# A change to a kernel

A Trainium2 kernel in raw Bass. Each change is traced through the code before it is run; then its result is given, and at the end why.

## The inputs

From the reference program:

~~~python
D_MODEL = 2048
BATCH = 1
SEQ = 256
DEPTH = 1
DEC_BATCH = 8
DEC_SEQ = 1
PAST_LEN = 2048
PAGE_SIZE = 128
HEAD_DIM = 64
N_HEADS_A = 16
N_KV_A = 2
G_A = N_HEADS_A // N_KV_A
N_HEADS_B = 16
D_A = N_HEADS_A * HEAD_DIM
D_B = N_HEADS_B * HEAD_DIM
D_MIX = D_A + D_B
D_IN = D_A + 2 * N_KV_A * HEAD_DIM + 3 * D_B
WINDOW_A = 128
DILATIONS = ((128, 1), (512, 4), (2048, 16))
WINDOW_B_MAX = 2048
ROT_DIM = HEAD_DIM // 4
ROPE_THETA = 500000.0
D_FF = 5632
CONV_W = 3
BLOCK = 128
EPS = 1e-6
NEG = -1e30
kernel_name = 'hymba_swa_sink_dilated_convffn_step'
_drawn_inputs = setup_inputs
def setup_inputs(seed: int = 0) -> dict:
    key = jax.random.key(seed)
    ks = jax.random.split(key, 24)
    def nrm(k, shape, scale):
        return jax.random.normal(k, shape, jnp.float32) * scale
    na = min(WINDOW_A, PAST_LEN)
    nbf = min(WINDOW_B_MAX, PAST_LEN)
    return {
        'x_prompt': nrm(ks[0], (BATCH, SEQ, D_MODEL), 1.0),
        'x_sample': nrm(ks[1], (DEC_BATCH, DEC_SEQ, D_MODEL), 1.0),
        'cache_a_k': nrm(ks[2], (DEPTH, DEC_BATCH, na, N_KV_A, HEAD_DIM), 1.0),
        'cache_a_v': nrm(ks[3], (DEPTH, DEC_BATCH, na, N_KV_A, HEAD_DIM), 1.0),
        'cache_b_k': nrm(ks[4], (DEPTH, DEC_BATCH, nbf, N_HEADS_B, HEAD_DIM), 1.0),
        'cache_b_v': nrm(ks[5], (DEPTH, DEC_BATCH, nbf, N_HEADS_B, HEAD_DIM), 1.0),
        'state_conv': nrm(ks[6], (DEPTH, DEC_BATCH, CONV_W - 1, D_FF), 1.0),
        'w_in': nrm(ks[7], (DEPTH, D_MODEL, D_IN), D_MODEL ** -0.5),
        'w_out': nrm(ks[8], (DEPTH, D_MIX, D_MODEL), D_MIX ** -0.5),
        'attn_sinks': nrm(ks[9], (DEPTH, N_KV_A, G_A), 0.5),
        'g_out_a': 1.0 + nrm(ks[10], (DEPTH, D_A), 0.05),
        'g_out_b': 1.0 + nrm(ks[11], (DEPTH, D_B), 0.05),
        'g_pre_mix': 1.0 + nrm(ks[12], (DEPTH, D_MODEL), 0.05),
        'g_post_mix': 1.0 + nrm(ks[13], (DEPTH, D_MODEL), 0.05),
        'g_pre_ffn': 1.0 + nrm(ks[14], (DEPTH, D_MODEL), 0.05),
        'g_post_ffn': 1.0 + nrm(ks[15], (DEPTH, D_MODEL), 0.05),
        'w_gate': nrm(ks[16], (DEPTH, D_MODEL, D_FF), D_MODEL ** -0.5),
        'w_up': nrm(ks[17], (DEPTH, D_MODEL, D_FF), D_MODEL ** -0.5),
        'conv_w': nrm(ks[18], (DEPTH, CONV_W, D_FF), CONV_W ** -0.5),
        'conv_b': nrm(ks[19], (DEPTH, D_FF), 0.02),
        'w_down': nrm(ks[20], (DEPTH, D_FF, D_MODEL), D_FF ** -0.5),
    }
def setup_inputs(seed=0):
    import zlib
    import numpy as np
    out = dict(_drawn_inputs(seed))
    spreads = {}
    factors = {'attn_sinks': 4.401, 'conv_b': 4.979}
    for name, (base, spread) in spreads.items():
        noise = np.random.default_rng([zlib.crc32(name.encode()), seed]).standard_normal(out[name].shape)
        drawn = base * np.exp(spread * noise) if base else spread * noise
        out[name] = __import__('jax').numpy.asarray(drawn.astype(out[name].dtype))
    for name, factor in factors.items():
        out[name] = (out[name] * factor).astype(out[name].dtype)
    return out
~~~

## The kernel

This version passes the check below. Parts that the changes do not touch are left out, as marked.

~~~python
from contextlib import ExitStack
import numpy as np
import concourse.bass as bass
from concourse import mybir
F32 = mybir.dt.float32
F32R = mybir.dt.float32r
ALU = mybir.AluOpType
ACT = mybir.ActivationFunctionType
AX = mybir.AxisListType
P = 128
D_MODEL, D_FF = 2048, 5632
HD, H_A, KV_A, H_B = 64, 16, 2, 16
SEQ, NDEC, PAST = 256, 8, 2048
TOK = SEQ + NDEC
# ... lines 15 to 18 left out
NEG = 1e30
MT = D_MODEL // P
OT = 8
FT = D_FF // P
CH = 1024
RING = 4
G_IN = 17
G_OUT = D_MODEL // 256
G_FF = D_FF // 256
N_IN, N_OUTA, N_OUTB, N_GU, N_DOWN = G_IN * 4, G_OUT * 2, G_OUT * 2, G_FF * 8, 2 * FT
# ... lines 29 to 35 stand in the diff
B_OUTB = STEPS
B_GU = B_OUTB + N_OUTB
B_DOWN = B_GU + N_GU
KEYS_B = 320
KB = KEYS_B + 1
KA = WINDOW_A + 1
KSPLIT_B = ((0, 128), (128, 256), (256, KB))
KSPLIT_A = ((0, 65), (65, KA))
C_GPM, C_GQM, C_GPF, C_GQF = 0, 16, 32, 48
C_GOUT = 64
C_CW = 80
# ... lines 47 to 51 left out
T_MA, T_MB, T_COS, T_SIN, T_MD = 0, 384, 768, 768 + TOK, 768 + 2 * TOK
N_TAB = T_MD + KB
# ... lines 54 to 59 left out
GROUPS = groups_in()
GI = {(kind, t): gi for gi, (kind, t, _) in enumerate(GROUPS)}
def q_group(T):
    return GI[("qB", T)] if T < 4 else GI[("qA", T - 4)]
def group_end(gi):
    return 4 * (gi + 1) if gi < G_IN else N_IN + 2 * (gi - G_IN + 1)
# ... lines 66 to 82 stand in the diff
    "aload": [63],
    "A": [57, 58, 59, 60, 61, 62, 63, 64, 65, 66, 67, 68, 69, 70, 71, 72],
    "aS": [70],
    "aT": [71],
    "aR": [74],
# ... lines 88 to 92 left out
def make_plan():
    plan = {n: [] for n in range(-1, N_ATT + 1)}
    add = lambda n, *s: plan[n].append(s)
    for gi in range(G_IN):
        add(4 * gi + 4, "evac", gi)
    for g in range(G_OUT):
        add(N_IN + 2 * g + 2, "evac", G_IN + g)
    add(2, "ss")
# ... lines 101 to 108 stand in the diff
            add(s0 + STEP["T"][t], "T", t, a)
# ... lines 110 to 122 stand in the diff
        add(STEP["W0"][j], "W", 0, j)
    add(STEP["ND0"][0], "ND", 0)
    add(53, "vtr", 4)
    add(54, "vdec")
    add(STEP["aload"][0], "aload")
# ... lines 128 to 142 left out
    return plan
PLAN = make_plan()
ORDER = {}
for _n in sorted(PLAN):
# ... lines 147 to 153 stand in the diff
    return MISC.index((kind,) + args)
class Line:
    def __init__(self, eng, sem):
        self.eng, self.sem, self.n, self.at = eng, sem, 0, 0
    def do(self, ins):
        ins.then_inc(self.sem, 1)
        self.n += 1
        return self.n
    def need(self, n):
        self.eng.wait_ge(self.sem, self.at + n)
    def step(self, ins):
        self.need(self.do(ins))
    def loop(self, i, per):
        self.at, self.start, self.per = i * per, self.n, per
    def end(self, trips):
        assert self.n - self.start == self.per
        self.at = 0
# ... lines 171 to 177 stand in the diff
            return ctx.enter_context(nc.semaphore(name))
        def sb(name, shape, dt=F32, into=ctx):
            return into.enter_context(nc.sbuf_tensor(name, shape, dt))
        xT = sb("xT", [P, MT, TOK])
# ... lines 182 to 185 left out
        ident = sb("ident", [P, P])
        ones = sb("ones", [P, P])
        eps = sb("eps", [P, 1])
        rB = sb("rB", [P, TOK])
# ... lines 190 to 196 left out
        with ExitStack() as att:
            def sa(name, shape, dt=F32):
                return sb(name, shape, dt, att)
            tab = sa("tab", [P, N_TAB])
            oBh = sa("oBh", [P, OT, TOK], F32R)
            oBl = sa("oBl", [P, OT, TOK], F32R)
            qs = sa("qs", [P, 2, 2, TOK])
            ks = sa("ks", [P, 2, 2, TOK])
# ... lines 205 to 212 stand in the diff
            vnA = sa("vnA", [P, 2, P])
            onat = sa("onat", [P, 2, OT * P])
            Sm = sa("Sm", [P, 2, 384])
            PT = sa("PT", [P, 2, 384])
            r1 = sa("r1", [P, 2, TOK])
            sh = sa("sh", [P, 2, TOK])
            junk = sh[:, :, 0:256]
# ... lines 220 to 228 stand in the diff
                KtA = sb("KtA", [P, NDEC, KA], F32, a2)
                VtA = sb("VtA", [65, 2, NDEC, P], F32, a2)
                aSc = sb("aSc", [65, 256], F32, a2)
# ... lines 232 to 241 stand in the diff
            gl = sb("gl", [P, FT, TOK], F32R, ffn)
            U = sb("U", [P, 2, NU], F32, ffn)
            cv = sb("cv", [P, 2, NU - 2], F32, ffn)
            ge = sb("ge", [P, 2, TOK], F32, ffn)
# ... lines 246 to 249 left out
        U_dec = U[:, :, SEQ + 2:NU].rearrange("p k (s c) -> p k s c", c=3)
        def per_head(c):
            return small[:, c:c + 16].rearrange("p (t b a) -> p t b a", t=2, b=2)
        mn, ll, es, rl = (per_head(c) for c in (0, 16, 32, 48))
# ... lines 254 to 260 stand in the diff
        x_landed = [sem(f"x_landed{c}") for c in range(4)]
        gains_landed, par_landed = sem("gains_landed"), sem("par_landed")
        tab_landed = sem("tab_landed")
# ... lines 264 to 266 left out
        weights_used = sem("weights_used")
# ... lines 268 to 271 left out
        evac_done = sem("evac_done")
        misc_ready = sem("misc_ready")
        misc_free = sem("misc_free")
# ... lines 275 to 280 left out
        o_taken = sem("o_taken")
        sinkarg_ready = sem("sinkarg_ready")
        sinkexp_ready = sem("sinkexp_ready")
# ... lines 284 to 294 stand in the diff
        od_sq = sem("od_sq")
# ... lines 296 to 302 stand in the diff
        x1_ready, h2h_ready, h2l_ready = sem("x1_ready"), sem("h2h_ready"), sem("h2l_ready")
        sum_ready = sem("sum_ready")
        rB_ready = sem("rB_ready")
# ... lines 306 to 315 left out
        dve_line, act_line, pool_line = sem("dve_line"), sem("act_line"), sem("pool_line")
# ... lines 317 to 322 left out
        def _(sp):
            def load(c, src):
                n, slot, _ = c
# ... lines 326 to 366 stand in the diff
            for c in range(1, 4):
                sp.dma_start(xT[:, 4 * c:4 * c + 4], d["x"][:, 4 * c:4 * c + 4]).then_inc(x_landed[c], 16)
                load(chunk(0, 0, 4, c), d["w_in"][GROUPS[0][2], c])
            sp.dma_start(par[:, C_CW:], d["par"][:, C_CW:]).then_inc(par_landed, 16)
            sp.dma_start(ident[:], d["ident"]).then_inc(tab_landed, 16)
# ... lines 372 to 379 stand in the diff
            with sp.Fori(0, G_FF) as i:
                for j in range(4):
                    load(chunk(B_GU, i, 8, j), d["w_gate"][i * 4 + j])
# ... lines 383 to 387 left out
            for jj in (0, 1, 5, 2, 3, 6, 4, 7):
                sp.wait_ge(out_ready[jj], 1)
                sp.dma_start(d["out_y"][:, 2 * jj:2 * jj + 2], yT[:, 2 * jj:2 * jj + 2]).then_inc(stored, 16)
            sp.wait_ge(stored, 16 * (MT // 2))
        @block.scalar
        def _(act):
            line = Line(act, act_line)
            def split(c):
# ... lines 396 to 399 left out
                nc.scalar.copy(wh[:, slot], raw[:, slot]).then_inc(hi_ready, 1)
            def free_misc(ins):
                ins.then_inc(misc_free, 1)
            def stage(kind, *a):
                if kind == "ss":
                    act.wait_ge(misc_ready, misc(kind, *a) + 1)
                    act.wait_ge(const_ready, 1)
                    free_misc(nc.scalar.activation(rms[:], ps[:, B_M, 0:TOK], ACT.Sqrt, bias=eps[:], scale=1.0 / D_MODEL))
                elif kind == "vtr":
                    T, = a
                    act.wait_ge(misc_ready, misc(kind, *a) + 1)
                    if 2 <= T < 4:
                        act.wait_ge(pv_ready, number("V", T - 2, 3))
                    if T == 4:
                        nc.scalar.copy(vnA[:], ps[:, B_M, 0:256].rearrange("p (b c) -> p b c", b=2)).then_inc(misc_free, 1)
                    else:
                        nc.scalar.copy(vn[:, T % 2], ps[:, B_M].rearrange("p (b c) -> p b c", b=2)).then_inc(misc_free, 1)
# ... lines 417 to 431 stand in the diff
                    p = n % 2
                    act.wait_ge(masked_ready, n)
                    line.do(nc.scalar.activation(Sm[:, p, 0:P], Sm[:, p, 0:P], ACT.Exp, scale=-1.0,
                                                 bias=mn[:, T % 2, 0, h:h + 1], accum_out=ll[:, T % 2, 0, h:h + 1]))
                    nc.scalar.activation(Sm[:, p, P:384], Sm[:, p, P:384], ACT.Exp, scale=-1.0,
                                         bias=mn[:, T % 2, 1, h:h + 1],
                                         accum_out=ll[:, T % 2, 1, h:h + 1]).then_inc(exp_ready, 1)
                elif kind == "T":
# ... lines 440 to 443 left out
                    nc.scalar.copy(PT[:, n % 2], ps[:, B_T, 0:384]).then_inc(pt_copied, 1)
# ... lines 445 to 448 left out
                elif kind == "aS":
                    act.wait_ge(misc_ready, misc(kind, *a) + 1)
                    line.do(nc.scalar.copy(aSc[0:65, 0:128], ps[0:65, B_M, 0:128]))
                    nc.scalar.copy(aSc[0:64, 128:256], ps[0:64, B_M, 128:256]).then_inc(misc_free, 1)
                elif kind == "aT":
                    act.wait_ge(a_min, 1)
                    nc.scalar.activation(aP[:], ps[:, B_M, 0:KA], ACT.Exp, scale=-1.0, bias=amn,
                                         accum_out=al).then_inc(misc_free, 1)
                    nc.scalar.activation(aes, aes, ACT.Exp).then_inc(a_exp, 1)
                elif kind == "aR":
# ... lines 459 to 480 stand in the diff
                    for b in range(2):
                        for c in range(2):
                            k = line.do(nc.scalar.activation(
# ... lines 484 to 489 left out
                    nc.scalar.activation(rm2, ss2, ACT.Sqrt, bias=eps[:], scale=1.0 / (OT * P)).then_inc(norm_a, 1)
                elif kind == "W":
                    X, j = a
                    act.wait_ge(misc_ready, misc(kind, *a) + 1)
                    dst = oBh[:, j, 0:SEQ] if X == 0 else hh[:, j, 0:SEQ]
                    nc.scalar.activation(dst, ps[:, B_M, 0:SEQ], ACT.Copy,
                                         scale=par[:, C_GOUT + 8 * X + j:C_GOUT + 8 * X + j + 1]).then_inc(oh_ready, 1)
                elif kind == "ND":
                    X, = a
                    act.wait_ge(od_sum, X + 1)
                    nc.scalar.activation(rd[:, 1], rd[:, 0], ACT.Sqrt, bias=eps[:], scale=1.0 / (OT * P)).then_inc(norm_a, 1)
                    act.wait_ge(od_gained, X + 1)
                    dst = oBh[:, :, SEQ:TOK] if X == 0 else hh[:, 0:OT, SEQ:TOK]
                    nc.scalar.copy(dst, od[:, 3]).then_inc(oh_ready, 1)
# ... lines 504 to 506 left out
            for j in range(MT):
                if j % 4 == 0:
                    act.wait_ge(x_landed[j // 4], 16)
                nc.scalar.activation(hh[:, j], xT[:, j], ACT.Copy,
                                     scale=par[:, C_GPM + j:C_GPM + j + 1]).then_inc(xh_ready, 1)
# ... lines 512 to 540 left out
            for jj in range(MT // 2):
                act.wait_ge(x1_ready, jj + 1)
                for j in (2 * jj, 2 * jj + 1):
                    nc.scalar.activation(hh[:, j], xT[:, j], ACT.Copy,
                                         scale=par[:, C_GPF + j:C_GPF + j + 1]).then_inc(h2h_ready, 1)
            def ffn_gate(i, first):
# ... lines 547 to 554 left out
                if first:
                    act.wait_ge(sum_ready, 2)
                    nc.scalar.activation(rms[:], ps[:, B_M, 0:TOK], ACT.Sqrt, bias=eps[:],
                                         scale=1.0 / D_MODEL).then_inc(norm_a, 1)
                act.wait_ge(u_ready, i + 1)
                for k in range(2):
                    nc.scalar.activation(cv[:, k], U[:, k, 0:NU - 2], ACT.Identity,
                                         scale=par[:, bass.ds(i * 2 + (C_CW + k), 1)],
# ... lines 563 to 592 left out
            nc.scalar.activation(rms[:], ps[:, 4, 0:TOK], ACT.Sqrt, bias=eps[:], scale=1.0 / D_MODEL).then_inc(norm_a, 1)
        @block.vector
        def _(dve):
# ... lines 596 to 601 left out
            def wide(x, n=2):
                return x.unsqueeze(1).to_broadcast([x.shape[0], n, x.shape[1]])
# ... lines 604 to 609 left out
            def evac(gi):
                dve.wait_ge(weights_used, group_end(gi))
                b = 2 * (gi % 2)
                src = ps[:, b:b + 2, 0:TOK]
                if gi >= G_IN:
                    g = gi - G_IN
                    V.tensor_copy(yT[:, 2 * g:2 * g + 2], src).then_inc(evac_done, 1)
                    return
                kind, t, _ = GROUPS[gi]
# ... lines 619 to 625 stand in the diff
                    line.do(V.tensor_copy(kdup[0:64, 1], kA[64:128]))
                    V.tensor_copy(kdup[64:128, 1], kA[64:128]).then_inc(evac_done, 1)
# ... lines 628 to 634 stand in the diff
                    line.step(rotate(qs[:, t % 2], src, 2, -SCALE))
                    kv = t // 2
                    for half in range(2):
# ... lines 638 to 641 left out
                        if half == 0:
                            line.do(ins)
                        else:
                            ins.then_inc(evac_done, 1)
# ... lines 646 to 660 stand in the diff
                elif kind == "ss":
                    dve.wait_ge(misc_free, misc(kind, *a) + 1)
                    dve.wait_ge(misc_ready, misc(kind, *a) + 1)
                    dve.wait_ge(tab_landed, 32)
                    dve.wait_ge(par_landed, 16)
                    line.do(V.tensor_scalar(sinkn, par[:, C_SINK:C_SINK + H_A + 1], -1.0, None, ALU.mult))
# ... lines 667 to 674 stand in the diff
                    p = n % 2
                    dve.wait_ge(scores_ready, n)
                    if n > 2:
# ... lines 678 to 685 left out
                    V.tensor_tensor_reduce(
                        out=Sm[:, p, P:384], in0=ps[:, B_S, P:384], in1=tab[:, m + P:m + 384], scale=1.0, scalar=init,
                        op0=ALU.add, op1=ALU.min, accum_out=mn[:, T % 2, 1, h:h + 1]).then_inc(masked_ready, 1)
                elif kind == "L":
# ... lines 690 to 692 left out
                    V.tensor_tensor(es[:, T % 2], mn[:, T % 2], wide(sk), ALU.add).then_inc(sinkarg_ready, 1)
                elif kind == "O":
# ... lines 695 to 697 left out
                    if T >= 4:
                        dve.wait_ge(misc_ready, misc("W", 0, 2 * (T - 4) + 1) + 1)
# ... lines 700 to 704 left out
                    for b in range(2):
                        ins = V.tensor_tensor(
# ... lines 707 to 713 left out
                elif kind == "aT":
                    dve.wait_ge(misc_ready, misc(kind, *a) + 1)
# ... lines 716 to 721 left out
                    V.tensor_scalar(aP[:], aP[:], ari, None, ALU.mult).then_inc(a_p, 1)
                elif kind == "aV":
                    dve.wait_ge(misc_ready, misc(kind, *a) + 1)
                    o = ps[:, B_M, 0:P].rearrange("p (s h) -> p s h", h=H_A)
                    for kv in range(2):
                        for half in range(2):
# ... lines 728 to 730 left out
                            if (kv, half) == (1, 1):
                                ins.then_inc(misc_free, 1)
                            else:
# ... lines 734 to 751 stand in the diff
                    V.tensor_scalar(bP[:], bP[:], bri, None, ALU.mult).then_inc(b_p, 1)
                elif kind == "N":
                    X, = a
                    dve.wait_ge(norm_a, 2 * X + 1)
# ... lines 756 to 762 left out
                elif kind == "W":
                    X, j = a
                    dve.wait_ge(oh_ready, number_oh(kind, *a))
                    hi = oBh[:, j, 0:SEQ] if X == 0 else hh[:, j, 0:SEQ]
                    lo = oBl[:, j, 0:SEQ] if X == 0 else hh[:, OT + j, 0:SEQ]
                    V.scalar_tensor_tensor(lo, ps[:, B_M, 0:SEQ], par[:, C_GOUT + 8 * X + j:C_GOUT + 8 * X + j + 1],
                                           hi.bitcast(F32), ALU.mult, ALU.subtract).then_inc(misc_free, 1)
# ... lines 770 to 776 stand in the diff
                    dve.wait_ge(misc_ready, misc(kind, *a) + 1)
                    V.tensor_reduce(rd[:, 0], ps[:, B_M, 0:OT * NDEC].rearrange("p (j s) -> p s j", s=NDEC),
                                    AX.X, ALU.add).then_inc(od_sum, 1)
                    dve.wait_ge(norm_a, 2 * X + 2)
# ... lines 781 to 783 left out
                    V.tensor_tensor(od[:, 3], od[:, 2], g, ALU.mult).then_inc(od_gained, 1)
                    dve.wait_ge(oh_ready, number_oh(kind, *a))
                    dve.wait_ge(od_gained, X + 1)
                    hi = oBh[:, :, SEQ:TOK] if X == 0 else hh[:, 0:OT, SEQ:TOK]
                    lo = oBl[:, :, SEQ:TOK] if X == 0 else hh[:, OT:2 * OT, SEQ:TOK]
                    V.tensor_tensor(lo, od[:, 3], hi.bitcast(F32), ALU.subtract).then_inc(misc_free, 1)
# ... lines 790 to 792 left out
            for j in range(MT):
                dve.wait_ge(xh_ready, j + 1)
                V.scalar_tensor_tensor(hl[:, j], xT[:, j], par[:, C_GPM + j:C_GPM + j + 1],
                                       hh[:, j].bitcast(F32), ALU.mult, ALU.subtract).then_inc(xl_ready, 1)
# ... lines 797 to 831 left out
            def ffn(i, first):
# ... lines 833 to 846 left out
                for tap in (1, 2):
                    for k in range(2):
                        ins = V.scalar_tensor_tensor(
# ... lines 850 to 873 left out
            for half in range(2):
# ... lines 875 to 880 left out
                for m in range(8):
                    dve.wait_ge(ysq2_ready, 8 * half + m + 1)
                    j = 8 * half + m
                    V.tensor_scalar(yT[:, j], ps[:, (m + 4) % 8, 0:TOK], par[:, C_GQF + j:C_GQF + j + 1], None,
                                    ALU.mult).then_inc(down_v, 1)
            dve.wait_ge(norm_a, 7)
            V.reciprocal(rB[:], rms[:]).then_inc(rB_ready, 1)
# ... lines 888 to 894 left out
        def _(pool):
            line = Line(pool, pool_line)
            G = nc.gpsimd
            def stage(kind, *a):
                if kind == "evac":
                    gi, = a
                    if gi >= G_IN:
                        return
                    what, t, _ = GROUPS[gi]
                    if what == "kvA":
                        pool.wait_ge(evac_done, gi + 1)
                        G.dma_start(d["out_ka"], kA[:]).then_inc(other_stored, 16)
                        G.dma_start(d["out_va"], vT[:, 0]).then_inc(v_stored, 16)
                    elif what == "kB":
                        pool.wait_ge(evac_done, gi + 1)
                        G.dma_start(d["out_kb"][t], ks[:, t % 2]).then_inc(kv_stored[t % 2], 16)
# ... lines 911 to 932 stand in the diff
                    G.tensor_copy(KtA[:, :, 64], kA[:, SEQ:TOK]).then_inc(aq_ready, 1)
# ... lines 934 to 939 stand in the diff
                                ALU.mult).then_inc(xsq_ready, 1)
            for n in range(N_ATT + 1):
                for s in PLAN[n]:
                    stage(*s)
            def clear_squares():
                G.memset(sqa[:], 0.0).then_inc(ysq_used, 1)
            def add_squares(c, k):
                pool.wait_ge(ysq_ready, k + (8 * c + 1))
                pool.wait_ge(ysq_used, k + (SUMS * c + 1))
                src = sq2 if c == 1 and k % 2 else sq[:]
                G.tensor_tensor(sqa[:], sqa[:], src, ALU.add).then_inc(ysq_used, 1)
            pool.wait_ge(misc_free, len(MISC))
# ... lines 952 to 958 left out
            for jj in range(OWN, MT // 2):
                y2 = yT[:, 2 * jj:2 * jj + 2]
                G.tensor_tensor(y2, y2, rB[:].unsqueeze(1).to_broadcast([P, 2, TOK]), ALU.mult).then_inc(yr_ready, 1)
# ... lines 962 to 1000 left out
        def _(pe):
# ... lines 1002 to 1018 left out
            def take_misc(kind, *a):
                n = misc(kind, *a)
                if n:
                    pe.wait_ge(misc_free, n)
            def stage(kind, *a):
                if kind == "ss":
                    pe.wait_ge(const_ready, 2)
                    for j in range(MT):
                        if j % 4 == 0:
# ... lines 1028 to 1042 stand in the diff
                    pe.wait_ge(evac_done, GI[("vB", T) if T < 4 else ("kvA", 0)] + 1)
                    take_misc(kind, *a)
                    w = 2 if T < 4 else 1
                    for b in range(2):
# ... lines 1047 to 1049 left out
                    ins.then_inc(misc_ready, 1)
                elif kind == "vdec":
                    take_misc(kind, *a)
                    nc.tensor.transpose(ps[0:NDEC, B_M, 0:P], vT[:, 0, SEQ:TOK], ident[:]).then_inc(misc_ready, 1)
                elif kind == "S":
                    T, h = a
                    n = number(kind, *a)
                    pe.wait_ge(evac_done, (GI[("kB", T)] if T < 4 else q_group(T)) + 1)
# ... lines 1058 to 1091 left out
                elif kind == "aS":
# ... lines 1093 to 1099 left out
                    ins.then_inc(misc_ready, 1)
                elif kind == "aT":
# ... lines 1102 to 1105 left out
                    ins.then_inc(misc_ready, 1)
                elif kind == "aR":
# ... lines 1108 to 1111 left out
                    ins.then_inc(misc_ready, 1)
                elif kind == "aV":
                    pe.wait_ge(VtA_full, 16)
                    take_misc(kind, *a)
                    for s in range(NDEC):
                        for c, (k0, k1) in enumerate(KSPLIT_A):
                            ins = nc.tensor.matmul(ps[:, B_M, H_A * s:H_A * s + H_A], VtA[0:k1 - k0, c, s],
# ... lines 1119 to 1130 stand in the diff
                    pe.wait_ge(onat_scaled, X + 1)
                    take_misc(kind, *a)
                    for b in range(2):
                        ins = nc.tensor.transpose(ps[:, B_M, P * b:P * b + P], onat[:, b, P * j:P * j + P], ident[:])
                    ins.then_inc(misc_ready, 1)
                elif kind == "ND":
                    X, = a
                    pe.wait_ge(od_sq, X + 1)
                    take_misc(kind, *a)
                    nc.tensor.matmul(ps[:, B_M, 0:OT * NDEC], ones[:], od[:, 1].rearrange("p j s -> p (j s)"),
                                     start=True, stop=True).then_inc(misc_ready, 1)
# ... lines 1142 to 1149 left out
            for n in range(N_ATT):
                if n < N_IN:
                    gi, c = n // 4, n % 4
                    if c == 0 and gi >= 2:
                        pe.wait_ge(evac_done, gi - 1)
# ... lines 1155 to 1227 left out
def shape_tables():
    tab = np.zeros((P, N_TAB), np.float32)
# ... lines 1230 to 1254 left out
    return np.array(sorted(dist, reverse=True))
def kernel(**inputs):
# ... lines 1257 to 1259 left out
    asc = np.ascontiguousarray
# ... lines 1261 to 1263 left out
    arrays = {
# ... lines 1265 to 1270 left out
    arrays["par"] = asc(np.concatenate([
# ... lines 1272 to 1274 left out
        st.reshape(P, FT * 2 * NDEC), np.broadcast_to(sinks, (P, H_A)), np.tile(sinks, NDEC)[:, None],
    ], axis=1))
# ... lines 1277 to 1280 left out
    for n in ("w_gate", "w_up"):
        w = v[n][0].reshape(4, 4, P, G_FF, 256)
        arrays[n] = asc(w.transpose(3, 0, 2, 1, 4)).reshape(4 * G_FF, P, CH)
    w = v["w_down"][0].reshape(FT, P, 2, CH)
    arrays["w_down"] = asc(w.transpose(2, 0, 1, 3)).reshape(2 * FT, P, CH)
    k = v["cache_a_k"][0].reshape(NDEC, WINDOW_A, P).transpose(2, 0, 1)
# ... lines 1287 to 1296 stand in the diff
    }
# ... lines 1298 to 1305 stand in the diff
    kb, vb = (r[n].transpose(3, 0, 2, 1).reshape(TOK, H_B, HD) for n in ("out_kb", "out_vb"))
    cv = r["out_conv"].transpose(1, 0, 2).reshape(D_FF, 2 + 2 * NDEC)
    last = SEQ - WINDOW_A
# ... lines 1309 to 1317 left out
~~~

## The check

Each version is built for the chip and then run in the instruction-level simulator with its race detector on. The run must end, and the outputs must be finite and agree with the reference within bounds. A version can fail by a data race, a semaphore race, a deadlock, NaN or inf, wrong values, a read of memory that it has not written, or a refusal by the build. The simulator fills memory that was never written with NaN and refuses most reads of bytes that still belong to an earlier tile.

## Change 1, to the kernel above

~~~diff
--- before.py
+++ after.py
@@ -29,7 +29,6 @@
 CHUNKS = N_IN + N_OUTA + N_OUTB + N_GU + N_DOWN
 SUMS = MT // 2
 OWN = 2
-AHEAD = 6
 OUT_V = 5
 STEPS = N_IN + N_OUTA
 N_ATT = STEPS
@@ -66,17 +65,13 @@
 STEP = {
     "T": [1, 1, 1, 1, 1, 1, 1, 1],
     "V": [2, 2, 2, 2, 2, 2, 2, 2],
-    "qI": [-3, 2],
-    "mul": [-2, 4],
-    "bS": [2, 6],
-    "bT": [3, 11],
-    "pO": [3, 11],
-    "pI": [3, 12],
-    "bM": [7, 15],
-    "bV": [8, 16],
+    "qsel": [-3, -3],
+    "vdx": [1],
+    "bS": [-2, 3],
+    "bR": [0, 5],
+    "bV": [3, 8],
     "gap": [3, 3, 3, 2],
     "s": [1, 2, 2, 1],
-    "qk": [-3],
     "N0": [59],
     "W0": [60, 61, 62, 62, 64, 65, 66, 67],
     "ND0": [67],
@@ -101,8 +96,8 @@
     for t in range(4):
         e = 12 * t + 12
         gap = STEP["gap"][t]
-        add(e + STEP["qk"][0], "qk", t)
         add(e + 1, "vtr", t)
+        add(e + STEP["vdx"][0], "vdx", t)
         for a in range(4):
             s0 = e + STEP["s"][t] + gap * a
             add(s0, "S", t, a)
@@ -110,13 +105,9 @@
             add(s0 + STEP["V"][t], "V", t, a)
         add(s0 + STEP["V"][t], "O", t)
         for v in range(2):
-            add(e + STEP["qI"][v], "qI", 2 * t + v)
-            add(e + STEP["mul"][v], "mul", 2 * t + v)
+            add(e + STEP["qsel"][v], "qsel", 2 * t + v)
             add(e + STEP["bS"][v], "bS", 2 * t + v)
-            add(e + STEP["bT"][v], "bT", 2 * t + v)
-            add(e + STEP["pO"][v], "pO", 2 * t + v)
-            add(e + STEP["pI"][v], "pI", 2 * t + v)
-            add(e + STEP["bM"][v], "bM", 2 * t + v)
+            add(e + STEP["bR"][v], "bR", 2 * t + v)
             add(e + STEP["bV"][v], "bV", 2 * t + v)
     add(STEP["N0"][0], "N", 0)
     for j in range(OT):
@@ -147,7 +138,7 @@
     for _s in PLAN[_n]:
         ORDER.setdefault(_s[0], []).append(_s[1:])
 MISC = [s for n in sorted(PLAN) for s in PLAN[n]
-        if s[0] in ("ss", "qk", "vtr", "vdec", "aS", "aT", "aR", "aV", "W", "ND", "bT")]
+        if s[0] in ("ss", "vtr", "vdx", "vdec", "aS", "aT", "aR", "aV", "W", "ND", "bS", "bR", "bV")]
 def number(kind, *args):
     return ORDER[kind].index(args) + 1
 def misc(kind, *args):
@@ -171,7 +162,7 @@
         self.n = self.start + trips * self.per
 def number_oh(kind, *args):
     return [s for n in sorted(PLAN) for s in PLAN[n] if s[0] in ("W", "ND")].index((kind,) + args) + 1
-def build(nc, d, q_dram, p_dram):
+def build(nc, d):
     ctx = ExitStack()
     with ctx:
         def sem(name):
@@ -205,8 +196,9 @@
             vT = sa("vT", [P, 2, TOK])
             vn = sa("vn", [P, 2, 2, 256])
             vdec = sa("vdec", [NDEC, P])
-            qk = sa("qk", [NDEC, 512])
-            vself = sa("vself", [P, 4, 2, NDEC])
+            v8 = sa("v8", [NDEC, 256])
+            Qsel = sa("Qsel", [P, 2, 260])
+            pT = sa("pT", [P, 384])
             qA = sa("qA", [P, NDEC, H_A])
             kA = sa("kA", [P, TOK])
             kdup = sa("kdup", [P, KV_A, TOK])
@@ -220,9 +212,8 @@
             small = sa("small", [P, 128])
             od = sa("od", [P, 4, OT, NDEC])
             rd = sa("rd", [P, 3, NDEC])
-            bSc = sa("bSc", [P, 48])
-            bSm = sa("bSm", [16, KB])
-            bP = sa("bP", [16, KB])
+            bSm = sa("bSm", [P, KB])
+            bP = sa("bP", [P, KB])
             with ExitStack() as a2:
                 xsq = sb("xsq", [P, MT, TOK], F32, a2)
             with ExitStack() as a2:
@@ -232,10 +223,8 @@
                 aP = sb("aP", [P, KA], F32, a2)
                 aPT = sb("aPT", [65, 256], F32, a2)
             with ExitStack() as a2:
-                Kd = sb("Kd", [P, 3, NDEC, P], F32, a2)
-                qb = sb("qb", [P, NDEC, P], F32, a2)
-                Vd = sb("Vd", [P, NDEC, KB], F32, a2)
-                Pb = sb("Pb", [P, NDEC, KB], F32, a2)
+                Kt = sb("Kt", [P, 2, NDEC, KB], F32, a2)
+                Vk = sb("Vk", [P, 3, NDEC, P], F32, a2)
         NU = SEQ + 2 + 3 * NDEC
         with ExitStack() as ffn:
             gh = sb("gh", [P, FT, TOK], F32R, ffn)
@@ -254,7 +243,7 @@
         ss4 = small[:, 64:68].rearrange("p (b c) -> p b c", b=2)
         ss2, rm2, ri2 = small[:, 68:70], small[:, 70:72], small[:, 72:74]
         amn, al, aes, ari = (small[:, c:c + 1] for c in (74, 75, 76, 77))
-        bmn, bl, bri = (small[0:16, c:c + 1] for c in (78, 79, 80))
+        bmn, bl, bri = (small[:, c:c + 1] for c in (78, 79, 80))
         sinkn = small[:, 82:82 + H_A + 1]
         ps = ctx.enter_context(nc.psum_tensor("ps", [P, 8, 512], F32))
         B_S, B_T, B_O, B_M = 4, 5, 6, 7
@@ -284,11 +273,9 @@
         kv_stored = [sem(f"kv_stored{c}") for c in range(2)]
         v_stored = sem("v_stored")
         KtA_landed, VtA_landed, VtA_full = sem("KtA_landed"), sem("VtA_landed"), sem("VtA_full")
-        Kd_landed, Kd_full, Vd_landed = sem("Kd_landed"), sem("Kd_full"), sem("Vd_landed")
-        q_out, qb_landed, p_out, Pb_landed = sem("q_out"), sem("qb_landed"), sem("p_out"), sem("Pb_landed")
-        kq_ready = sem("kq_ready")
-        bS_ready, bV_ready = sem("bS_ready"), sem("bV_ready")
-        vp_ready = sem("vp_ready")
+        Kt_landed = [sem(f"Kt_landed{c}") for c in range(2)]
+        Vk_landed, Vk_full = sem("Vk_landed"), sem("Vk_full")
+        qsel_ready = sem("qsel_ready")
         norm_a = sem("norm_a")
         onat_scaled = sem("onat_scaled")
         oh_ready = sem("oh_ready")
@@ -296,7 +283,6 @@
         od_sum = sem("od_sum")
         od_gained = sem("od_gained")
         aq_ready = sem("aq_ready")
-        zero_ready = sem("zero_ready")
         a_min, a_exp, a_p = sem("a_min"), sem("a_exp"), sem("a_p")
         b_exp, b_p = sem("b_exp"), sem("b_p")
         ysq_ready, ysq_used = sem("ysq_ready"), sem("ysq_used")
@@ -326,41 +312,6 @@
                 if not isinstance(n, int) or n >= RING:
                     sp.wait_ge(lo_ready, n - (RING - 1))
                 sp.dma_start(raw[:, slot], src).then_inc(raw_landed[slot], 16)
-            def stage(kind, *a):
-                if kind == "ss":
-                    sp.wait_ge(misc_ready, misc("ss") + 1)
-                    sp.wait_ge(zero_ready, 1)
-                    load_K(0)
-                    load_V(0)
-                elif kind == "bS" and a[0] + 1 < OT:
-                    load_K(a[0] + 1)
-                elif kind == "bM" and a[0] + 1 < OT:
-                    load_V(a[0] + 1)
-                elif kind == "qI":
-                    u, = a
-                    t, v = u // 2, u % 2
-                    sp.wait_ge(misc_free, misc("qk", t) + 1)
-                    sp.dma_start(Kd[64:65, 2], qk[:, 256 + P * v:256 + P * v + P]).then_inc(Kd_full, 16)
-                    sp.wait_ge(q_out, 16 * (t + 1))
-                    sp.dma_start(qb[:], q_dram[t, :, P * v:P * v + P].unsqueeze(0).to_broadcast([P, NDEC, P])
-                                 ).then_inc(qb_landed, 16)
-                elif kind == "pI":
-                    u, = a
-                    sp.wait_ge(p_out, 16 * (u + 1))
-                    if u:
-                        sp.wait_ge(bV_ready, u)
-                    for h in range(2):
-                        src = p_dram[u].rearrange("(s h) k -> h s k", h=2)[h].unsqueeze(0)
-                        sp.dma_start(Pb[64 * h:64 * h + 64], src.to_broadcast([64, NDEC, KB])).then_inc(Pb_landed, 16)
-            def load_K(u):
-                if u:
-                    sp.wait_ge(bS_ready, u)
-                sp.dma_start(Kd[:, 0:2], d["kb"][u, :, 0:2]).then_inc(Kd_landed, 16)
-                sp.dma_start(Kd[0:64, 2], d["kb"][u, 0:64, 2]).then_inc(Kd_landed, 16)
-            def load_V(u):
-                if u:
-                    sp.wait_ge(vp_ready, u)
-                sp.dma_start(Vd[:, :, 0:KEYS_B], d["vb"][u]).then_inc(Vd_landed, 16)
             sp.dma_start(par[:, 0:C_CW], d["par"][:, 0:C_CW]).then_inc(gains_landed, 16)
             sp.dma_start(xT[:, 0:4], d["x"][:, 0:4]).then_inc(x_landed[0], 16)
             load(chunk(0, 0, 4, 0), d["w_in"][GROUPS[0][2], 0])
@@ -372,8 +323,6 @@
             sp.dma_start(tab[:], d["tab"]).then_inc(tab_landed, 16)
             for n in range(4, N_IN):
                 load(chunk(n, 0, 4, 0), d["w_in"][GROUPS[n // 4][2], n % 4])
-                for s in PLAN.get(n - AHEAD, ()):
-                    stage(*s)
             with sp.Fori(0, (N_OUTA + N_OUTB) // 4) as i:
                 for j in range(4):
                     load(chunk(N_IN, i, 4, j), d["w_out"][i * 4 + j])
@@ -417,15 +366,12 @@
                 elif kind == "vdec":
                     act.wait_ge(misc_ready, misc(kind) + 1)
                     nc.scalar.copy(vdec[:], ps[0:NDEC, B_M, 0:P]).then_inc(misc_free, 1)
-                elif kind == "qk":
+                elif kind == "vdx":
                     t, = a
                     act.wait_ge(misc_ready, misc(kind, *a) + 1)
                     if t:
-                        act.wait_ge(q_out, 16 * t)
-                        act.wait_ge(Kd_full, 16 * 2 * t)
-                    nc.scalar.copy(qk[:], ps[0:NDEC, B_M]).then_inc(misc_free, 1)
-                    act.wait_ge(misc_free, misc(kind, *a) + 1)
-                    act.dma_start(q_dram[t], qk[:, 0:256]).then_inc(q_out, 16)
+                        act.wait_ge(Vk_full, 16 * 2 * t)
+                    nc.scalar.copy(v8[:], ps[0:NDEC, B_M, 0:256]).then_inc(misc_free, 1)
                 elif kind == "S":
                     T, h = a
                     n = number(kind, *a)
@@ -459,22 +405,24 @@
                     act.wait_ge(misc_ready, misc(kind, *a) + 1)
                     line.do(nc.scalar.copy(aPT[0:65, 0:128], ps[0:65, B_M, 0:128]))
                     nc.scalar.copy(aPT[0:64, 128:256], ps[0:64, B_M, 128:256]).then_inc(misc_free, 1)
-                elif kind == "bT":
+                elif kind == "bS":
                     u, = a
                     act.wait_ge(misc_free, misc(kind, *a) + 1)
+                    if u:
+                        act.wait_ge(misc_ready, misc("bR", u - 1) + 1)
                     nc.scalar.activation(bP[:], bSm[:], ACT.Exp, scale=-1.0, bias=bmn, accum_out=bl).then_inc(b_exp, 1)
-                elif kind == "pO":
-                    u, = a
-                    act.wait_ge(b_p, u + 1)
-                    act.dma_start(p_dram[u], bP[:]).then_inc(p_out, 16)
+                elif kind == "bR":
+                    act.wait_ge(misc_ready, misc(kind, *a) + 1)
+                    line.do(nc.scalar.copy(pT[:, 0:256], ps[:, B_M, 0:256]))
+                    nc.scalar.copy(pT[0:65, 256:384], ps[0:65, B_M, 256:384]).then_inc(misc_free, 1)
                 elif kind == "bV":
                     u, = a
-                    act.wait_ge(vp_ready, u + 1)
-                    for s in range(NDEC):
-                        ins = nc.scalar.activation(Pb[:, s], Pb[:, s], ACT.Identity, accum_out=od[:, 0, u, s:s + 1])
-                        if s < NDEC - 1:
+                    act.wait_ge(misc_ready, misc(kind, *a) + 1)
+                    for h in range(2):
+                        ins = nc.scalar.copy(od[64 * h:64 * h + 64, 0, u], ps[64 * h:64 * h + 64, B_M, h:h + 15:2])
+                        if h == 0:
                             line.do(ins)
-                    ins.then_inc(bV_ready, 1)
+                    ins.then_inc(misc_free, 1)
                 elif kind == "N":
                     X, = a
                     act.wait_ge(o_taken, 4 * X + 4)
@@ -619,7 +567,7 @@
                 if kind == "kvA":
                     line.step(rotate(kA[:].unsqueeze(1), src[:, 0:1], 1, 1.0))
                     dve.wait_ge(v_stored, 16 * 4)
-                    dve.wait_ge(misc_ready, misc("vtr", 3) + 1)
+                    dve.wait_ge(misc_ready, misc("vdx", 3) + 1)
                     line.do(V.tensor_tensor(vT[:, 0], src[:, 1], rB[:], ALU.mult))
                     line.do(V.tensor_copy(kdup[0:64, 0], kA[0:64]))
                     line.do(V.tensor_copy(kdup[64:128, 0], kA[0:64]))
@@ -628,7 +576,7 @@
                 elif kind == "qB":
                     if t >= 2:
                         dve.wait_ge(scores_ready, number("S", t - 2, 3))
-                        dve.wait_ge(misc_ready, misc("qk", t - 2) + 1)
+                        dve.wait_ge(qsel_ready, 3 * (2 * t - 2))
                     rotate(qs[:, t % 2], src, 2, -SCALE).then_inc(evac_done, 1)
                 elif kind == "qA":
                     dve.wait_ge(scores_ready, number("S", t + 2, 3))
@@ -646,15 +594,14 @@
                 elif kind == "kB":
                     if t >= 2:
                         dve.wait_ge(scores_ready, number("S", t - 2, 3))
-                        dve.wait_ge(misc_ready, misc("qk", t - 2) + 1)
+                        dve.wait_ge(qsel_ready, 3 * (2 * t - 2))
                         dve.wait_ge(kv_stored[t % 2], 16)
                     rotate(ks[:, t % 2], src, 2, 1.0).then_inc(evac_done, 1)
                 else:
                     if t:
                         dve.wait_ge(v_stored, 16 * t)
-                        dve.wait_ge(misc_ready, misc("vtr", t - 1) + 1)
-                    line.step(V.tensor_tensor(vT[:], src, wide(rB[:]), ALU.mult))
-                    V.tensor_copy(vself[:, t], vT[:, :, SEQ:TOK]).then_inc(evac_done, 1)
+                        dve.wait_ge(misc_ready, misc("vdx", t - 1) + 1)
+                    V.tensor_tensor(vT[:], src, wide(rB[:]), ALU.mult).then_inc(evac_done, 1)
             def stage(kind, *a):
                 if kind == "evac":
                     evac(*a)
@@ -667,8 +614,7 @@
                     line.step(V.reciprocal(rB[:], rms[:]))
                     line.do(V.tensor_tensor(tab[:, T_COS:T_COS + TOK], tab[:, T_COS:T_COS + TOK], rB[:], ALU.mult))
                     line.do(V.tensor_tensor(tab[:, T_SIN:T_SIN + TOK], tab[:, T_SIN:T_SIN + TOK], rB[:], ALU.mult))
-                    line.step(V.memset(qA[:], 0.0))
-                    V.memset(Kd[64:128, 2], 0.0).then_inc(zero_ready, 1)
+                    line.do(V.memset(qA[:], 0.0))
                 elif kind == "S":
                     T, h = a
                     n = number(kind, *a)
@@ -734,18 +680,11 @@
                                 line.do(ins)
                 elif kind == "bS":
                     u, = a
-                    dve.wait_ge(kq_ready, u + 1)
-                    if u:
-                        dve.wait_ge(misc_ready, misc("bT", u - 1) + 1)
-                    V.tensor_reduce(bSc[:], Kd[:].rearrange("p c s (h e) -> p (c s h) e", h=2), AX.X,
-                                    ALU.add).then_inc(bS_ready, 1)
-                elif kind == "bT":
-                    u, = a
                     dve.wait_ge(misc_ready, misc(kind, *a) + 1)
                     if u:
-                        dve.wait_ge(p_out, 16 * u)
+                        dve.wait_ge(b_exp, u)
                     V.tensor_tensor_reduce(
-                        out=bSm[:], in0=ps[0:16, B_M, 0:KB], in1=tab[0:16, T_MD:T_MD + KB], scale=1.0, scalar=NEG,
+                        out=bSm[:], in0=ps[:, B_M, 0:KB], in1=tab[:, T_MD:T_MD + KB], scale=1.0, scalar=NEG,
                         op0=ALU.add, op1=ALU.min, accum_out=bmn).then_inc(misc_free, 1)
                     dve.wait_ge(b_exp, u + 1)
                     line.step(V.reciprocal(bri, bl))
@@ -770,7 +709,7 @@
                 elif kind == "ND":
                     X, = a
                     if X == 0:
-                        dve.wait_ge(bV_ready, OT)
+                        dve.wait_ge(misc_free, misc("bV", OT - 1) + 1)
                     else:
                         dve.wait_ge(misc_free, misc("aV") + 1)
                     V.tensor_tensor(od[:, 1], od[:, 0], od[:, 0], ALU.mult).then_inc(od_sq, 1)
@@ -911,22 +850,40 @@
                     elif what == "vB":
                         pool.wait_ge(evac_done, gi + 1)
                         G.dma_start(d["out_vb"][t], vT[:]).then_inc(v_stored, 16)
-                elif kind == "mul":
+                elif kind == "ss":
+                    pool.wait_ge(misc_ready, misc(kind) + 1)
+                    load_K(0)
+                    load_V(0)
+                    load_K(1)
+                elif kind == "qsel":
                     u, = a
-                    pool.wait_ge(Kd_landed, 32 * (u + 1))
-                    pool.wait_ge(Kd_full, 16 * (u + 1))
-                    pool.wait_ge(qb_landed, 16 * (u + 1))
-                    G.tensor_tensor(Kd[:], Kd[:], qb[:].unsqueeze(1).to_broadcast([P, 3, NDEC, P]),
-                                    ALU.mult).then_inc(kq_ready, 1)
-                elif kind == "bM":
+                    t, v = u // 2, u % 2
+                    pool.wait_ge(Kt_landed[v], 16 * (t + 1))
+                    pool.wait_ge(evac_done, GI[("kB", t)] + 1)
+                    G.tensor_copy(Kt[:, v, :, KEYS_B], ks[:, t % 2, v, SEQ:TOK]).then_inc(qsel_ready, 1)
+                    place = Qsel[:, v].rearrange("p (q r) -> p q r", q=2)
+                    q2 = qs[:, t % 2, v, SEQ:TOK].rearrange("p (q j) -> p q j", q=2)
+                    for h in range(2):
+                        G.tensor_copy(place[64 * h:64 * h + 64, :, h:h + 97:32],
+                                      q2[64 * h:64 * h + 64]).then_inc(qsel_ready, 1)
+                elif kind == "bS":
                     u, = a
-                    pool.wait_ge(Vd_landed, 16 * (u + 1))
-                    pool.wait_ge(evac_done, GI[("vB", u // 2)] + 1)
-                    line.step(G.tensor_copy(Vd[:, :, KEYS_B], vself[:, u // 2, u % 2]))
-                    pool.wait_ge(Pb_landed, 32 * (u + 1))
-                    G.tensor_tensor(Pb[:], Pb[:], Vd[:], ALU.mult).then_inc(vp_ready, 1)
+                    if u + 2 < OT:
+                        pool.wait_ge(misc_ready, misc(kind, *a) + 1)
+                        load_K(u + 2)
+                elif kind == "vdx":
+                    t, = a
+                    pool.wait_ge(misc_free, misc(kind, *a) + 1)
+                    load_vself(2 * t)
+                elif kind == "bV":
+                    u, = a
+                    if u + 1 < OT:
+                        pool.wait_ge(misc_ready, misc(kind, *a) + 1)
+                        load_V(u + 1)
+                        if u % 2 == 0:
+                            load_vself(u + 1)
                 elif kind == "aload":
-                    pool.wait_ge(bV_ready, OT)
+                    pool.wait_ge(misc_ready, misc("bV", OT - 1) + 1)
                     G.dma_start(KtA[:], d["ka"]).then_inc(KtA_landed, 16)
                     G.dma_start(VtA[0:64], d["va"]).then_inc(VtA_landed, 16)
                     pool.wait_ge(KtA_landed, 16)
@@ -934,6 +891,15 @@
                     pool.wait_ge(VtA_landed, 16)
                     pool.wait_ge(misc_free, misc("vdec") + 1)
                     G.dma_start(VtA[64:65, 0], vdec[:]).then_inc(VtA_full, 16)
+            def load_K(u):
+                G.dma_start(Kt[:, u % 2], d["kb"][u]).then_inc(Kt_landed[u % 2], 16)
+            def load_V(u):
+                G.dma_start(Vk[:, 0:2], d["vb"][u, :, 0:2]).then_inc(Vk_landed, 16)
+                G.dma_start(Vk[0:64, 2], d["vb"][u, 0:64, 2]).then_inc(Vk_landed, 16)
+            def load_vself(u):
+                v = u % 2
+                G.dma_start(Vk[64:65, 2], v8[:, P * v:P * v + P]).then_inc(Vk_full, 16)
+            G.memset(Qsel[:], 0.0)
             for c in range(4):
                 pool.wait_ge(x_landed[c], 16)
                 G.tensor_tensor(xsq[:, 4 * c:4 * c + 4], xT[:, 4 * c:4 * c + 4], xT[:, 4 * c:4 * c + 4],
@@ -1028,15 +994,12 @@
                             pe.wait_ge(xsq_ready, j // 4 + 1)
                         ins = nc.tensor.matmul(ps[:, B_M, 0:TOK], ones[:], xsq[:, j], start=j == 0, stop=j == MT - 1)
                     ins.then_inc(misc_ready, 1)
-                elif kind == "qk":
+                elif kind == "vdx":
                     t, = a
-                    pe.wait_ge(tab_landed, 32)
-                    pe.wait_ge(evac_done, GI[("kB", t)] + 1)
+                    pe.wait_ge(evac_done, GI[("vB", t)] + 1)
                     take_misc(kind, *a)
-                    for c, src in enumerate((qs, ks)):
-                        for m in range(2):
-                            ins = nc.tensor.transpose(ps[0:NDEC, B_M, 256 * c + P * m:256 * c + P * m + P],
-                                                      src[:, t % 2, m, SEQ:TOK], ident[:])
+                    for m in range(2):
+                        ins = nc.tensor.transpose(ps[0:NDEC, B_M, P * m:P * m + P], vT[:, m, SEQ:TOK], ident[:])
                     ins.then_inc(misc_ready, 1)
                 elif kind == "vtr":
                     T, = a
@@ -1119,12 +1082,34 @@
                                                    aPT[0:k1 - k0, P * c + H_A * s:P * c + H_A * s + H_A],
                                                    start=c == 0, stop=c == 1)
                     ins.then_inc(misc_ready, 1)
-                elif kind == "bT":
-                    pe.wait_ge(bS_ready, a[0] + 1)
+                elif kind == "bS":
+                    u, = a
+                    pe.wait_ge(qsel_ready, 3 * (u + 1))
+                    take_misc(kind, *a)
+                    v = u % 2
+                    for q in range(2):
+                        for j in range(4):
+                            ins = nc.tensor.matmul(ps[32 * j:32 * j + 32, B_M, 0:KB],
+                                                   Qsel[:, v, P * q + 32 * j:P * q + 32 * j + 32],
+                                                   Kt[:, v, 4 * q + j], start=q == 0, stop=q == 1)
+                    ins.then_inc(misc_ready, 1)
+                elif kind == "bR":
+                    u, = a
+                    pe.wait_ge(b_p, u + 1)
                     take_misc(kind, *a)
                     for c, (k0, k1) in enumerate(KSPLIT_B):
-                        ins = nc.tensor.transpose(ps[0:16, B_M, k0:k1], bSc[0:k1 - k0, 16 * c:16 * c + 16],
-                                                  ident[0:k1 - k0, 0:k1 - k0])
+                        ins = nc.tensor.transpose(ps[0:k1 - k0, B_M, P * c:P * c + P], bP[:, k0:k1], ident[:])
+                    ins.then_inc(misc_ready, 1)
+                elif kind == "bV":
+                    u, = a
+                    pe.wait_ge(Vk_landed, 32 * (u + 1))
+                    pe.wait_ge(Vk_full, 16 * (u + 1))
+                    take_misc(kind, *a)
+                    for s in range(NDEC):
+                        r = 32 * (s % 4) + 2 * (s // 4)
+                        for c, (k0, k1) in enumerate(KSPLIT_B):
+                            ins = nc.tensor.matmul(ps[:, B_M, 2 * s:2 * s + 2], Vk[0:k1 - k0, c, s],
+                                                   pT[0:k1 - k0, P * c + r:P * c + r + 2], start=c == 0, stop=c == 2)
                     ins.then_inc(misc_ready, 1)
                 elif kind == "W":
                     X, j = a
@@ -1287,10 +1272,11 @@
     arrays["ka"] = asc(np.concatenate([k[:, :, 0:64], np.zeros((P, NDEC, 1), np.float32), k[:, :, 64:]], axis=2))
     arrays["va"] = asc(v["cache_a_v"][0].reshape(NDEC, 2, 64, P).transpose(2, 1, 0, 3))
     rows = PAST - rows_b_dist()
-    k = v["cache_b_k"][0][:, rows].reshape(NDEC, KEYS_B, OT, P)
+    k = v["cache_b_k"][0][:, rows].reshape(NDEC, KEYS_B, OT, P).transpose(2, 3, 0, 1)
+    arrays["kb"] = asc(np.concatenate([k, np.zeros((OT, P, NDEC, 1), np.float32)], axis=3))
+    k = v["cache_b_v"][0][:, rows].reshape(NDEC, KEYS_B, OT, P)
     k = np.concatenate([k, np.zeros((NDEC, 384 - KEYS_B, OT, P), np.float32)], axis=1)
-    arrays["kb"] = asc(k.reshape(NDEC, 3, P, OT, P).transpose(3, 2, 1, 0, 4))
-    arrays["vb"] = asc(v["cache_b_v"][0][:, rows].reshape(NDEC, KEYS_B, OT, P).transpose(2, 3, 0, 1))
+    arrays["vb"] = asc(k.reshape(NDEC, 3, P, OT, P).transpose(3, 2, 1, 0, 4))
     outs = {
         "out_y": (P, MT, TOK), "out_ka": (P, TOK), "out_va": (P, TOK),
         "out_kb": (4, P, 2, TOK), "out_vb": (4, P, 2, TOK), "out_conv": (P, FT, 2 + 2 * NDEC),
@@ -1298,8 +1284,7 @@
     nc = bacc.Bacc("TRN2", target_bir_lowering=False, num_devices=1)
     d = {n: nc.dram_tensor("in_" + n, a.shape, F32, kind="ExternalInput").ap() for n, a in arrays.items()}
     d.update({n: nc.dram_tensor(n, s, F32, kind="ExternalOutput").ap() for n, s in outs.items()})
-    build(nc, d, nc.dram_tensor("q_dram", (4, NDEC, 256), F32, kind="Internal").ap(),
-          nc.dram_tensor("p_dram", (OT, 16, KB), F32, kind="Internal").ap())
+    build(nc, d)
     r = run_bass_kernel_spmd(nc, [{"in_" + n: a for n, a in arrays.items()}], core_ids=[0]).results[0]
     y = r["out_y"].transpose(2, 1, 0).reshape(TOK, D_MODEL)
     ka, va = r["out_ka"].T.reshape(TOK, KV_A, HD), r["out_va"].T.reshape(TOK, KV_A, HD)
~~~

### Trace

1. Hunks in order.
- `AHEAD` goes. `STEP`/`make_plan` swap qk, qI, mul, bT, pO, pI, bM for qsel, vdx, bR, and give bS, bV new steps. `MISC` gets vdx, bS, bR, bV.
- SBUF: `v8`, `Qsel`, `pT`, `Kt`, `Vk` replace `qk`, `vself`, `bSc`, `Kd`, `qb`, `Vd`, `Pb`; `bSm`, `bP`, `bmn`, `bl`, `bri` widen to 128 partitions.
- Semaphores: `Kt_landed[2]`, `Vk_landed`, `Vk_full`, `qsel_ready` are added; `zero_ready`, `q_out`, `p_out` and others go.
- SP loses its stages. ACT gains vdx, bS, bR and changes bV. DVE changes its waits and bS. Pool gains ss, qsel, bS, vdx, bV and the loads. PE gains vdx, bS, bR, bV.
- Host layouts of `kb`, `vb` swap; both DRAM scratch tensors go.

2. Space. Old overlay: 12288+4096+10272+10272 = 36928 bytes. New: `Kt` 2·8·321·4 = 20544 plus `Vk` 12288, so 32832. Outside it: +2080 +1536 +1024 −2048 −256 −192 = +2144. The net change is −1952 bytes, so there is no growth.

3. Placement in `Qsel`. `"p (q r) -> p q r"` on 260 gives r = 130. `h:h+97:32` names h, h+32, h+64, h+96: four columns, matching `q2` as [64,2,4]. Sample s=4q+j lands at 130q+32j+h. PE reads `P * q + 32 * j` for 32 columns. s=0: column h, local h. s=5 (q=1, j=1): column 162+h, window 160..191, local 2+h. s=7: 226+h, window 224..255, local 2+h. The output row is 32j+2q+h, exactly bV's `r = 32 * (s % 4) + 2 * (s // 4)` plus h. No foreign value falls in a window.

4. Does `start=q == 0` on four outputs in one bank damage a group? Each output covers one quadrant, 32j..32j+31. The Trainium skill's PSUM page gives the cleared region as the bank times the written quadrants, so j=1 leaves quadrant 0's bits alone, and q=1 adds. 321 fp32 columns are 1284 bytes, inside one bank. The groups are independent.

5. Who zeroes `Qsel`? `G.memset(Qsel[:], 0.0)` is first on Pool and carries no increment. The xsq products follow with `xsq_ready`; PE's ss matmuls wait for them, and Pool ss waits `misc_ready`. The first qsel, at n=9, follows that. Each Q7 core handles its own partitions in order, so the memset and copies stay per core; PE reads only after `qsel_ready` from later Pool copies. The chain orders the bytes, though it relies on a later instruction's completion covering an unmarked one. This is a residual risk, not a finding.

6. `Kt` life. Pool ss loads 0 and 1 after PE has read xsq, which shared the bytes. qsel(u) waits `Kt_landed[v]` at 16(t+1): u=0 16, u=5 48, u=7 64. The host array now has 321 columns, so the DMA writes column 320 as zero and the copy replaces it after landing. PE waits `3 * (u + 1)`. `load_K(u + 2)` follows `misc_ready` of bS(u), before qsel(u+2). Each semaphore has one load in flight. Slot and place are free when rewritten.

7. `qs`, `ks` reuse. qB/kB at t=2 wait `qsel_ready` 6 (u=0,1); at t=3, 12. qA t=0 waits only S(2,3). Could qsel(5) still read `qs[0]`? S(2,3) is at e+11, bS(5) at e+3 on PE, and bS(5) waited for 18. For T=3, S is at e+7, after bS(7) at e+3. That read is covered through PE.

8. Softmax. DVE reduces 128 rows with mask and `misc_free`; ACT bS waits for that, plus `misc_ready` of bR(u-1) before overwriting `bP`. DVE waits `b_exp` at u before rewriting `bSm`/`bmn`. Unused rows score zero from zeroed `Qsel`, so the sum is finite if the mask rows are. The lines filling `tab` at `T_MD` for rows 16 and up are left out, but the table starts as `np.zeros((P, N_TAB))`, so NaN is not the danger; masks set in only 16 rows would give wrong values. The printed code does not show that restriction.

9. bR. Three full-ident transposes give 128, 128 and 65 rows at columns 0, 128, 256. ACT copies exactly those. `pe.wait_ge(tab_landed, 32)` left with qk: who covers `ident`? bR(0) waits `b_p`, from DVE, which waited `tab_landed` 32 in ss; vtr/vdx wait `evac_done` from DVE likewise. `pT` reuse: bR(0) n=12, bV(0) 15, bR(1) 17, bV(1) 20, bR(2) 24; `take_misc` puts each bV read before the next bR copy. The removed wait is replaced transitively.

10. `Vk`. Chunk rows 128, 128, 65 match `KSPLIT_B`; `load_V` fills 0:64 of chunk 2 and `load_vself` row 64. vdx(t) copies both halves to `v8` after `Vk_full` 32t: t=0 none, t=1 32, t=3 96. `load_vself(2t)` comes at e+1, after Pool passed bV(2t-1) at e-4; `load_vself(2t+1)` waits for bV(2t). bV waits 32(u+1) and 16(u+1), last 256 and 128. Only one pair is in flight, so no count is met early. Host `vb` is (OT, P, 3, NDEC, P), matching both slices.

11. bV output. Columns 2s..2s+1, three matmuls each, sequential groups, so a later start clears bits, not finished data. ACT picks `h:h+15:2`, eight columns, per 64-partition head, into `od[..., 0, u]`. ND waits `misc_free` of bV(7), incremented by the second copy. Values and order agree.

12. Deadlock question. Each new MISC entry gives one ready and one free: vdx ACT, bS DVE, bR ACT, bV ACT. Within n=e+3, bV(0) precedes bS(1) on every engine. bV(0) needs vdx at e+1: PE, ACT, then Pool's DMA. ACT's vdx(t) needs `load_vself(2t-1)`, issued at e-9. DVE vB/kvA wait for the previous vdx, also earlier. No cycle appears.

13. Overlay exit. `aload` at 63 waits `misc_ready` of bV(7), planned at 56. `KtA`, `VtA`, `aSc`, `aP`, `aPT` take 14884 bytes, all over `Kt`, whose last reader bS(7) is older on PE.

14. No printed line breaks a value or an order. The riskiest new access is PE's read of the zeros in `Qsel`, closed by `pe.wait_ge(qsel_ready, 3 * (u + 1))`; the unmarked memset and the unseen mask rows leave some doubt. The forecast is a pass.

Verdict before the run: it passes the check (chance of passing: 77 in 100).

### Result

The version failed with a data race.

~~~text
RaceCondition: Single-core race (core 0)
READ(tab) without proper synchronization with prior op WRITE(tab) which is DVE instruction #26, but this READ is only synchronized with DVE instructions through #25.
Prior Instruction I-1502 : DVE TensorTensor wait:S[dve_line]>=2 out=[dt.float32@tab_set+768:[[1617, 128], [1, 264]]] in=[dt.float32@tab_set+768:[[1617, 128], [1, 264]], dt.float32@rB_set:[[264, 128], [1, 264]]] op=AluOpType.mult  update:S[dve_line]++1
Current Instruction I-1510 : DVE TensorScalarPtr wait:S[weights_used]>=4 out=[dt.float32@r1_set:[[528, 128], [1, 528]]] in=[dt.float32@ps_set:[[4096, 128], [512, 2], [1, 264]], -0.125, dt.float32@tab_set+768:[[1617, 128], [0, 2], [1, 264]]] op0=AluOpType.mult reverse0=False op1=AluOpType.mult reverse1=False apply_transpose=False is_tensor_scalar_addr=False is_scalar_tensor_tensor=True is_tensor_tensor_scan=False negate_second_output=False  update:S[dve_line]++1
~~~

## Trying a fix

The message names a read of `tab` at offset 768, which is `T_COS`, by I-1510 in the first `rotate`. The writer is I-1502, the cosine multiply by `rB`, DVE instruction #26; the read is synchronized only through #25. In the DVE stage "ss", `sinkn` and the reciprocal bring `dve_line` to 2, and that step is the last wait. The cosine, sine and `qA` operations raise it to 3, 4 and 5. The old `line.step(V.memset(qA[:], 0.0))` waited for 5 and so covered both table products; the change made it `line.do`. The wait `weights_used` >= 4 covers neither table product. One repair waits for both products before any evacuation. Restoring the step there also covers the later writes into `qA`; one wait serves every reader.

~~~diff
--- before.py
+++ after.py
@@ -615,5 +615,5 @@
                     line.do(V.tensor_tensor(tab[:, T_COS:T_COS + TOK], tab[:, T_COS:T_COS + TOK], rB[:], ALU.mult))
                     line.do(V.tensor_tensor(tab[:, T_SIN:T_SIN + TOK], tab[:, T_SIN:T_SIN + TOK], rB[:], ALU.mult))
-                    line.do(V.memset(qA[:], 0.0))
+                    line.step(V.memset(qA[:], 0.0))
                 elif kind == "S":
                     T, h = a
~~~

The step waits for `dve_line` to reach 5, after the cosine product, the sine product and the `qA` memset, so the first rotation and every later DVE reader follow them. It adds no increment, so no count or space total moves, and all it waits for is already issued, so it cannot deadlock. What remains is what this early stop hid: the unmarked `Qsel` memset on Pool and the mask rows above 15, which are not printed. A pass is likely. Chance of passing: 83 in 100.

The patched version failed with a data race.

~~~text
RaceCondition: Serialization hazard (Pool instruction with Q7 core 4 reading SBUF partitions 64-79 then Pool instruction with Q7 core 0 reading SBUF partitions 64-79): the earlier instruction is Pool instruction #16 and engine Pool is only synchronized with Pool instructions through #10 when the current instruction issues; two Q7 cores both reading, or both writing, the same 16 SBUF partitions at the same time can corrupt data and hang the Pool engine (seen on trn2 hardware). Make the Pool engine wait for the earlier instruction's completion before it issues the current one.
Earlier instruction:
I-2532 :  PL TensorCopy wait:S[evac_done]>=2 out=[dt.float32@Kt_set+320:[[5136, 128], [321, 8]]] in=[dt.float32@ks_set+256:[[1056, 128], [1, 8]]]  update:S[qsel_ready]++1
Current instruction:
[cut]
~~~

### A second try, on top of the first

The `tab` race is gone; it hid a hazard inside Pool. The message names #16, I-2532, the copy into `Kt`, and two Q7 cores on partitions 64-79, core 4 then core 0; Pool is synchronized only through #10. The current instruction is cut; the next copies that start at partition 64 are those of `h` = 1 into `place`. Cores count from the start partition, so they put core 0 on 64-79, where a copy over all 128 partitions puts core 4. The change added these copies with no wait on Pool. The clash recurs in reverse when the next `Kt` copy follows `h` = 1. A repair needs a completion wait on both sides. `qsel_ready` counts 3u+1, 3u+2 and 3u+3, so one wait after each half, for 3u+2+h, serves both.

~~~diff
--- before.py
+++ after.py
@@ -867,4 +867,5 @@
                         G.tensor_copy(place[64 * h:64 * h + 64, :, h:h + 97:32],
                                       q2[64 * h:64 * h + 64]).then_inc(qsel_ready, 1)
+                        pool.wait_ge(qsel_ready, 3 * u + 2 + h)
                 elif kind == "bS":
                     u, = a
~~~

The wait for 3u+2 finishes the `Kt` copy and the lower half before the upper half issues; the wait for 3u+3 finishes the upper half before any later full-width Pool instruction. Both counts come from instructions Pool has already issued, so neither can block for good, and every later increment follows its wait. The waits of PE and DVE keep their totals. The left-out mask rows and a further hidden hazard remain possible. Chance of passing: 82 in 100.

The patched version passed the check.

The run confirms both edits together; no run tested the Pool wait without the `dve_line` step, and the patched version was not run on a chip. It cures both faults and keeps the change. It gives up some overlap: before the `h` = 1 copy a wait for 3u+1 would do, since the `h` = 0 copy uses the same cores on 0-63, and the last wait holds Pool at once rather than at its next full-width instruction. The reverse clash that the second try names arises only from an even `u` to `u + 1`, whose "qsel" stages follow each other directly: after an odd `u` Pool waits for `misc_ready` of a later `bS` or `bV` stage before its next full-width copy, `KtA` included, and PE reaches that stage only after `qsel_ready` has counted 3u+3.

## Why change 1 failed

`do` only increments, while `step` also waits: a read of bytes that the same engine wrote needs a wait that covers the write, directly or through another engine, or an explicit drain between them. That rule is the check's.

On Pool, cores are counted from the operand's start partition, so two instructions whose starts differ can put two cores on the same 16 partitions. The old products over `Kd` and `Pb` spanned all 128 partitions and kept each core on its own.

On a chip, the Trainium skill's VectorE page says DRAIN does not make such a read safe, but that one intervening DVE op removed the staleness measured. Here the sine product and the memset intervene. Harm from the DVE fault is therefore unlikely in this order, though not run and not guaranteed. The Pool hazard is real on trn2.

The trace in hindsight. No step visited the `ss` hunk of DVE. Step 1 reduced it to "DVE changes its waits and bS", so the edit from `line.step` to `line.do` was never tested. Step 9 used "DVE, which waited `tab_landed` 32 in ss" for `ident`, without asking what orders the products that DVE writes into `tab` afterwards. The printed `Line` class would have shown it, together with `rotate(qs[:, t % 2], src, 2, -SCALE)`, for which `t < 2` adds no wait.

Step 5 also reasons wrongly, and this hid the second fault. It says that "the memset and copies stay per core", which is false for the copy with `h` = 1. The start partition of each Pool operand, compared with those of all earlier Pool instructions not yet waited for, would have shown the clash; the instruction directly before the `h` = 1 copy is the `h` = 0 copy, which does not overlap it. The step's chain for the memset itself holds: the xsq completions come after it and reach Pool through PE's `misc_ready`. No such chain lies between the `Kt` copy and the copies into `Qsel`.

Step 14's "No printed line breaks a value or an order" is false: each of the two messages names a missing order. Neither shows a wrong value. The mask rows that steps 8 and 14 doubted did no harm.

To carry over. When a block is deleted in raw Bass, compare `step` and `do` on its neighbours, and for each earlier write on that engine find the highest count still waited for before its first reader. When Pool instructions are added, list their start partitions: where two of them, adjacent or not, have different cores both reading, or both writing, the same 16 partitions, Pool needs a wait or an explicit drain between them that covers the earlier one's completion, directly or through another engine, and this holds in both directions.
